# A change to a kernel

A Trainium2 kernel in raw Bass. Each change is traced through the code before it is run; then its result is given, and at the end why.

## The inputs

From the reference program:

~~~python
D_MODEL = 2048
BATCH = 1
SEQ = 256
DEPTH = 2
N_MEM = 256
EPS = 1e-6
SC_WIDTH = 1024
SC_KERNEL = 3
SSD_HEADS = 32
SSD_HEAD_DIM = 64
SSD_WIDTH = SSD_HEADS * SSD_HEAD_DIM
SSD_STATE = 128
SSD_GROUPS = 4
SSD_CONV = 4
SSD_CHUNK = 128
SSD_CONV_DIM = SSD_WIDTH + 2 * SSD_GROUPS * SSD_STATE
DT_MIN = 0.001
DT_MAX = 0.1
MLA_HEADS = 16
MLA_Q_RANK = 768
MLA_KV_RANK = 512
MLA_NOPE = 128
MLA_ROPE = 64
MLA_V = 128
MLA_WIDTH = MLA_HEADS * MLA_V
ROPE_THETA = 10000.0
Q_BLOCK = 128
MEM_HEADS = 4
MEM_HEAD_DIM = 128
MEM_WIDTH = MEM_HEADS * MEM_HEAD_DIM
EVEN_SPLITS = (SC_WIDTH, SC_WIDTH, SC_WIDTH, SC_WIDTH,
               SSD_WIDTH, SSD_CONV_DIM, SSD_HEADS, MEM_WIDTH, MEM_WIDTH)
EVEN_IN = sum(EVEN_SPLITS)
EVEN_OUT = SC_WIDTH + SSD_WIDTH + MEM_WIDTH
ODD_SPLITS = (MLA_Q_RANK, MLA_KV_RANK, MLA_ROPE, MLA_WIDTH, MEM_WIDTH, MEM_WIDTH)
ODD_IN = sum(ODD_SPLITS)
ODD_OUT = MLA_WIDTH + MEM_WIDTH
DEPTH_2 = 1
CHUNK = 64
N_MIXERS = 4
D_FF = 4 * D_MODEL
LRU_C = 8.0
def setup_inputs(seed=0):
    out = dict(first_inputs(seed))
    for name, value in second_inputs(seed + 1).items():
        if name != "x":
            out[name + "_2"] = value
    return out
def setup_inputs(seed=0):
    import zlib
    import numpy as np
    out = dict(_drawn_inputs(seed))
    spreads = {}
    factors = {'mem_norm_w': 8.0,
     'ssd_conv_b': 4.463,
     'norm1_w': 4.374,
     'mla_q_norm_w': 8.0,
     'mla_kv_norm_w': 6.811,
     'norm2_2': 3.304,
     'final_norm_2': 2.883,
     'ret_gn_gain_2': 5.112}
    for name, (base, spread) in spreads.items():
        noise = np.random.default_rng([zlib.crc32(name.encode()), seed]).standard_normal(out[name].shape)
        drawn = base * np.exp(spread * noise) if base else spread * noise
        out[name] = __import__('jax').numpy.asarray(drawn.astype(out[name].dtype))
    for name, factor in factors.items():
        out[name] = (out[name] * factor).astype(out[name].dtype)
    return out
~~~

## The kernel

This version passes the check below. Parts that the changes do not touch are left out, as marked.

~~~python
from contextlib import ExitStack
import numpy as np
import concourse.bass as bass
from concourse import mybir
P = 128
T = 256
D = 2048
EPS = 1e-6
AHEAD = 2
HALF = 8
F32 = mybir.dt.float32
F32R = mybir.dt.float32r
# ... lines 13 to 21 left out
PHASES = {
# ... lines 23 to 28 left out
    "latent_tail": ([16] * 3, 1),
    "memq": ([16] * 4, 2),
    "mla": ([6, 6, 6, 8, 4, 4, 16, 16], 8),
# ... lines 32 to 37 left out
for _b in range(FF_BLOCKS):
    PHASES[f"up{_b}"] = ([16] * 4, 4)
# ... lines 40 to 56 left out
class Count:
    def __init__(self, first, per=0, i=0):
        self.first, self.per, self.i = first, per, i
    def __call__(self, j, lead=0):
        return self.i * self.per + (self.first + j + lead)
    def slot(self, j, n):
        assert self.per % n == 0
        return (self.first + j) % n
    def half(self, j, h, lead=0):
# ... lines 66 to 69 left out
def build(nc, streams, w_dt, vecs, consts, mla_mask, ret_tab, ret_decay, pos, x, mem, out):
    ctx = ExitStack()
    with ctx:
        def sb(name, shape, dt=F32):
            return ctx.enter_context(nc.sbuf_tensor(name, shape, dt))
        def sem(name):
            return ctx.enter_context(nc.semaphore(name))
        NB = 2
        raw = sb("raw", [P, 4, 16, 128])
        w_hi = sb("w_hi", [P, 4, 8, 128], F32R)
        w_lo = sb("w_lo", [P, 4, 8, 128], F32R)
        hs = sb("hs", [P, 16, 2, T], F32R)
        ys = sb("ys", [P, 20, 2, T], F32R)
# ... lines 83 to 89 stand in the diff
        con = sb("con", [P, NCONST])
        GEN = 4610
        gen = sb("gen", [P, GEN])
        pj = ctx.enter_context(nc.psum_tensor("pj", [P, 2, 512], F32))
# ... lines 94 to 96 left out
        ident, ones, upto, after = (con[:, CONST[n][0]:CONST[n][1]] for n in ("ident", "ones", "upto", "after"))
# ... lines 98 to 112 left out
        outs_per = {"gate_out": 8, "out0": 4, "out1": 4, "ret_out_a": 4, "ret_out_b": 4, "mla": 10}
# ... lines 114 to 122 left out
        def outputs(name, i=0):
            return Count(first_out[name], outs_per.get(name, len(PHASES[name][0])) if PHASES[name][1] > 1 else 0, i)
# ... lines 125 to 130 left out
        def part(name, i, j, h):
# ... lines 132 to 135 left out
            return c, j + AHEAD, 2 * c.slot(j + AHEAD, 2) + h, k if h else 0, max(n, k + 1) if h else min(n, k)
        def cut(j, n):
            return n // 2 if j >= 2 and n <= HALF else HALF
        loaded = [sem(f"weights_loaded{s}") for s in range(4)]
        hi_ready = sem("weights_hi_ready")
# ... lines 141 to 147 stand in the diff
            y_gate dt_logits dt_exp_in dt_exp dt_ready dte_logits dte_ready x_tile x_square
            x_spilled x_loaded acc_ready stat_ready var_ready rsqrt_ready h_hi h_ready conv_begun
            conv_done conv_tanh bc_ready cb_ready cb_taken brow_ready seg_rhs seg_ready decay_ready
# ... lines 151 to 158 left out
        S = {n: sem(n) for n in names}
        block = ctx.enter_context(nc.Block())
        total_panels = p0
        def run(engine, name, body, first=0):
# ... lines 163 to 171 left out
        NORM = {"ssd": 0, "b_latent": 4, "kv": 5, "q": 6, "b_final": 7, "b_ret": 8, "ret_a": 9, "ret_b": 13, "b_mlp": 17,
                "b_out": 18}
        RES = ["gate_out", "out0", "out1", "ret_out_a", "ret_out_b"] + [f"down{b}" for b in range(FF_BLOCKS)]
# ... lines 175 to 183 left out
        res = carve(0, [256, 256])
        sq, acc = [carve(512, [256, 256]), carve(1536, [256, 256])], carve(1024, [256, 256])
        nv, ny, nt, rstd_sq = carve(1794, [258, 258, 258, 258])
        rstd_final, = carve(4352, [258])
        rstd = wdt[:].rearrange("p a b -> p (a b)")[:, 0:258]
# ... lines 189 to 206 left out
        cosT, sinT, krA, krB, latr = carve(0, [256, 256, 256, 256, 2560])
        lraw = latr.rearrange("p (a t) -> p a t", a=10)
# ... lines 209 to 225 left out
        up_t = carve(0, [256, 256, 256, 256])
# ... lines 227 to 229 left out
        def _(sp):
            def load(name, i, j, reused=True):
# ... lines 232 to 234 left out
                if reused:
                    sp.wait_ge(split_ready, c.half(j - 4, 1))
                sp.dma_start(raw[:, c.slot(j, 4), 0:sizes[j], :].rearrange("p t c -> p (t c)"),
                             streams[name][i, :, a:b]).then_inc(loaded[c.slot(j, 4)], 16)
            sp.dma_start(mem_rows, mem.rearrange("b (r p) c -> p (b r) c", p=P)).then_inc(S["mem_rows"], 16)
# ... lines 240 to 254 left out
        def _(pool):
# ... lines 256 to 261 left out
            run(pool, "mem", spill)
            pool.wait_ge(S["x_tile"], 16)
# ... lines 264 to 280 left out
            def mla_body(i):
                pool.wait_ge(evacuated, outputs("mla", i)(2, 1 + NB))
# ... lines 283 to 286 left out
            run(pool, "mla", mla_body)
# ... lines 288 to 298 left out
        def _(act):
            A = nc.scalar.activation
            def split(name, i, j, h):
                it = part(name, i, j, h)
                if it:
                    c, p, s, a, b = it
                    act.wait_ge(loaded[c.slot(p, 4)], c.filled(p))
# ... lines 306 to 315 stand in the diff
                act.drain()
                A(y, y, ACT.Exp, scale=-0.5).then_inc(S["rsqrt_ready"], 1)
            act.dma_start(vec[:], vecs).then_inc(S["tables"], 16)
# ... lines 319 to 321 left out
            def row_square(k, src, r):
                junk = hs[:, 8 * k + 4 * r:8 * k + 4 * r + 4].rearrange("p a b c -> p (a b c)")
                A(junk, src[:, r], ACT.Square, accum_out=ss[:, 2 * k + r:2 * k + r + 1])
            def row_rsqrt(k, var, rsqrt_):
# ... lines 326 to 328 left out
                A(rs4[:, 2 * k:2 * k + 2], rs4[:, 2 * k:2 * k + 2], ACT.Exp, scale=-0.5).then_inc(S[rsqrt_], 1)
            def hi_columns(g, dst, w):
                act.wait_ge(S["transposed"], g + 1)
                for u in range(2):
                    c = 2 * (g % 8) + u
                    A(dst[:, c, 0], mx[:, g % 6, T * u:T * (u + 1)], ACT.Copy, scale=V(w, c)).then_inc(S["part_hi"], 1)
# ... lines 335 to 339 left out
            for s in range(4):
                act.wait_ge(loaded[s // 2], 16)
                A(w_hi[:, s], raw[:, s // 2, HALF * (s % 2):HALF * (s % 2) + HALF], ACT.Copy).then_inc(hi_ready, 1)
            act.wait_ge(S["tables"], 48)
            for g in range(8):
                hi_columns(g, ys, "mem_norm")
# ... lines 346 to 352 stand in the diff
                        row_square(1, rows, j)
                        if j == 1:
                            act.drain().then_inc(S["x_squares"], 1)
# ... lines 356 to 363 left out
            def value_rows(i, n):
                act.wait_ge(S["v_rows"], i * 4 + n + 1)
                A(values[:, :, 128 * n:128 * n + 128], mx[:, n, 0:256].rearrange("p (m c) -> p m c", m=2),
                  ACT.Copy).then_inc(S["v_rows_taken"], 1)
            for i in range(2):
                mem_body(i)
            def gate_body(i):
                for j in range(4):
                    if j == 1:
# ... lines 373 to 379 stand in the diff
            A(dtw[2], dtw[1], ACT.Exp)
            A(ea, vec[:, VEC["a_log"][0]:VEC["a_log"][1]], ACT.Exp)
            act.drain().then_inc(S["dt_exp"], 1)
# ... lines 383 to 390 stand in the diff
            A(dte, mx[:, 1, 0:32], ACT.Exp).then_inc(S["dte_ready"], 1)
            def residual(name, ppo):
                gains, column_gain = NEXT.get(name, ([], None))
                def body(i):
                    for j in range(len(PHASES[name][0])):
# ... lines 396 to 402 stand in the diff
                                act.wait_ge(S["x_tile"], i * 4 + (RES[name] + o + 1))
                            for k, gain in enumerate(gains):
                                ins = A(sq[k][o % 2], xT[:, i * 4 + o], ACT.Square, scale=dyn(gain, i, o))
                                if k == len(gains) - 1:
                                    ins.then_inc(S["x_square"], 1)
                            if column_gain:
                                A(hs[:, i * 4 + o, 0], xT[:, i * 4 + o], ACT.Copy,
                                  scale=dyn(column_gain, i, o)).then_inc(S["h_hi"], 1)
                run(act, name, body)
            def dyn(gain, i, o):
                return 1.0 if gain is None else vec[:, bass.ds(i * 4 + (VEC[gain][0] + o), 1)]
            def mem_exp(c, heads, scores, probs, vh, values_):
                for u in range(heads):
                    A(vh[u].rearrange("p (m c) -> p m c", m=2), values_(u), ACT.Copy)
                    act.wait_ge(S["mem_shift"], c(u, 1))
                    for q in range(2):
                        A(probs[u][:, T * q:T * q + T], scores(u)[:, T * q:T * q + T], ACT.Exp, scale=MEM_SCALE,
                          bias=mstat[:, 4 * u + q:4 * u + q + 1], accum_out=mstat[:, 4 * u + 2 + q:4 * u + 3 + q])
                    act.drain().then_inc(S["mem_probs"], 1)
            def ssd_body(i):
                O = outputs("ssd", i)
                M = Count(0, 1, i)
                for j in range(12):
                    if 2 <= j <= 7:
                        w = VEC["ssd_conv"][0] + 5 * (j - 2)
                        act.wait_ge(evacuated, O(j - 1, 1 + NB))
                        A(th[j % 2], cp[j % 2][:, 0:256], ACT.Identity, scale=vec[:, bass.ds(i * 30 + w, 1)],
# ... lines 430 to 436 left out
                    if j == 5:
                        act.wait_ge(S["mem_pt"], M(0, 1))
                        A(pt_s, mx[:, 4], ACT.Copy).then_inc(S["mem_pt_copied"], 1)
                    if j == 5:
                        act.wait_ge(S["cb_ready"], i * 1 + 1)
                        A(brow, mx[:, 0, 256:384], ACT.Copy).then_inc(S["brow_ready"], 1)
# ... lines 443 to 445 left out
                    if j >= 8:
                        act.wait_ge(evacuated, O(j - 1, 1 + NB))
                        A(sz[:, j - 8], cp[j % 2][:, 3:259], ACT.Tanh, scale=0.5).then_inc(S["z_tanh"], 1)
                    if j == 10:
                        act.wait_ge(S["state_ready"], i * 1 + 1)
                        A(state, mx[:, 5], ACT.Copy).then_inc(S["state_copied"], 1)
                    if j == 11:
                        act.wait_ge(S["ssd_gated"], i * 1 + 1)
                        A(ssq, xs, ACT.Square).then_inc(S["ssd_squares"], 1)
                    split("ssd", i, j, 0)
# ... lines 456 to 462 stand in the diff
                rsqrt(i * 1 + 1, em[0][:, 0:256], em[0][:, 256:512])
            act.wait_ge(S["x_spilled"], 16)
            run(act, "ssd", ssd_body)
            residual("out0", 2)
            rsqrt(NORM["b_latent"] + 1, nv, ny)
            def copy_body(name):
# ... lines 469 to 475 stand in the diff
            act.wait_ge(S["angle_ready"], 1)
            A(sinT, ang, ACT.Sin)
            A(cosT, ang, ACT.Sin, scale=0.5)
            act.drain().then_inc(S["sin_ready"], 1)
            for j in range(3):
                if j == 2:
                    act.wait_ge(S["x_spilled"], 32)
# ... lines 483 to 489 stand in the diff
            def memq_body(i):
                O = outputs("memq", i)
                M = Count(4, 2, i)
                for j in range(4):
                    if j == 3:
                        mem_exp(M, 2, lambda u: mx[:, u], [p_m[:, 0:512], p_m[:, 512:1024]],
# ... lines 496 to 502 stand in the diff
                A(mt_m, mz_m, ACT.Tanh, scale=0.5).then_inc(S["mz_tanh"], 1)
                for u in range(2):
                    act.wait_ge(S["mem_pt"], M(u, 1))
                    A(pt_m[:, 512 * u:512 * u + 512], mx[:, 2 + u], ACT.Copy).then_inc(S["mem_pt_copied"], 1)
                split("memq", i, 3, 1)
            act.wait_ge(S["kv_loaded"], 16)
            run(act, "memq", memq_body)
            def mla_body(i):
                O = outputs("mla", i)
                for j in range(8):
                    if j == 6:
                        act.wait_ge(S["mla_shift"], i * 1 + 1)
                        for u in range(2):
                            for q, a, b in ((0, 0, 128), (1, 128, 384)):
                                k = 2 * u + q
                                e = s_[:, 384 * u + a:384 * u + b]
                                A(e, e, ACT.Exp, scale=MLA_SCALE, bias=pstat[:, k:k + 1],
                                  accum_out=pstat[:, 4 + k:5 + k])
                        act.drain().then_inc(S["mla_probs"], 1)
                    if j == 7:
                        act.wait_ge(S["mla_vt"], i * 1 + 1)
                        A(vrow_, mx[:, 2], ACT.Copy).then_inc(S["mla_vrow"], 1)
                        act.wait_ge(S["mla_pt"], i * 1 + 1)
                        A(pt_.rearrange("p (u c) -> p u c", u=2), mx[:, 3:5, 0:384],
                          ACT.Copy).then_inc(S["mla_pt_copied"], 1)
# ... lines 528 to 540 stand in the diff
            run(act, "mla", mla_body)
            residual("out1", 2)
            rsqrt(NORM["b_final"] + 1, nv, ny)
            rsqrt(NORM["b_ret"] + 1, nv, ny)
            def ret_body(name, first):
                def body(i):
                    O = outputs(name, i)
                    for j in range(12):
                        if 6 <= j <= 9:
                            n = j - 6
                            act.wait_ge(S["ret_vt"], i * 4 + (4 * first + n + 1))
                            for k in range(2):
                                ins = A(vrow_r[:, k, 128 * n:128 * n + 128], mx[:, 1 + n % 2, 128 * k:128 * k + 128],
                                        ACT.Copy, scale=rstd[:, 256 + k:257 + k],
                                        accum_out=v_sum[:, 4 * k + n:4 * k + n + 1])
                            ins.then_inc(S["ret_vrow"], 1)
                        if j == 10:
# ... lines 558 to 560 left out
                            A(kv[:, 0:1024], o_psum, ACT.Copy).then_inc(S["ret_o"], 1)
                        if j >= 9:
                            n = j - 9
                            act.wait_ge(evacuated, O(j - 1, 1 + NB))
                            A(th_r[:, T * (n % 2):T * (n % 2) + T], sg_r[:, n], ACT.Tanh,
                              scale=0.5).then_inc(S["ret_tanh"], 1)
# ... lines 567 to 573 stand in the diff
                run(act, name, body)
            for ph, first in (("ret_a", 0), ("ret_b", 4)):
                ret_body(ph, first)
                residual("ret_out" + ph[3:], 1)
            rsqrt(NORM["b_mlp"] + 1, nv, ny)
            for b in range(FF_BLOCKS):
# ... lines 580 to 586 stand in the diff
            rsqrt(NORM["b_out"] + 1, nv[:, 256:258], ny[:, 256:258])
            act.wait_ge(S["fin_scale"], 1)
            for g in range(1, 8, 2):
                act.wait_ge(S["fin_rows"], g + 1)
                A(rows[:, g // 4, 512 * (g % 4):512 * (g % 4) + 512], fin_bank(g), ACT.Copy,
                  scale=rstd[:, 256 + g // 4:257 + g // 4]).then_inc(S["fin_act"], 1)
        @block.vector
        def _(dve):
            v = nc.vector
            TT, TS, STT = v.tensor_tensor, v.tensor_scalar, v.scalar_tensor_tensor
            def split(name, i, j, h):
                it = part(name, i, j, h)
                if it:
                    c, p, s, a, b = it
# ... lines 601 to 617 stand in the diff
                dve.drain()
                return TT(dst[1], src, dst[0].bitcast(F32), ALU.subtract)
            def newton(vv, y, t, out_, s=1.0):
# ... lines 621 to 624 left out
                TS(t, t, -0.5, 1.5, ALU.mult, ALU.add)
# ... lines 626 to 629 left out
            def variance(k, bank, n, vv, a=0, b=T):
                dve.wait_ge(S["stat_ready"], k)
                TS(vv, mx[:, bank, a:b], 1.0 / n, EPS, ALU.mult, ALU.add).then_inc(S["var_ready"], 1)
# ... lines 633 to 636 left out
            v.nop().then_inc(evacuated, NB)
            def row_variance(k, squares, var):
                dve.wait_ge(S[squares], 1)
                TS(var4[:, 2 * k:2 * k + 2], ss[:, 2 * k:2 * k + 2], 1.0 / D, EPS, ALU.mult,
                   ALU.add).then_inc(S[var], 1)
# ... lines 642 to 644 left out
            def row_scale(k, src, r):
                return TS(src[:, r], src[:, r], rs4[:, 2 * k + r:2 * k + r + 1], None, ALU.mult)
            def lo_columns(g, dst, w):
                for u in range(2):
                    c = 2 * (g % 8) + u
                    dve.wait_ge(S["part_hi"], 16 * (g >= 16) + 2 * (g % 8) + 2)
                    STT(out=dst[:, c, 1], in0=mx[:, g % 6, T * u:T * u + T], scalar=V(w, c),
                        in1=dst[:, c, 0].bitcast(F32), op0=ALU.mult, op1=ALU.subtract).then_inc(S["part_taken"], 1)
# ... lines 653 to 657 left out
            for s in range(4):
                dve.wait_ge(hi_ready, s + 1)
                TT(w_lo[:, s], raw[:, s // 2, HALF * (s % 2):HALF * (s % 2) + HALF], w_hi[:, s].bitcast(F32),
# ... lines 661 to 663 left out
            def mem_body(i):
                for j in range(8):
# ... lines 666 to 669 left out
                    split("mem", i, j, 0)
                    evac("mem", i, j, keys[:, j] if j < 4 else vt[j % 2])
# ... lines 672 to 694 left out
            def gate_body(i):
# ... lines 696 to 716 left out
                STT(out=a_g, in0=u_g[:, 2:258], scalar=tap(2), in1=e_g, op0=ALU.mult, op1=ALU.add)
                split("gate", i, 3, 0)
                evac("gate", i, 3, b_g)
                split("gate", i, 3, 1)
                dve.drain()
                STT(out=e_g, in0=a_g, scalar=0.5, in1=b_g, op0=ALU.mult, op1=ALU.mult)
# ... lines 723 to 725 left out
            run(dve, "gate", gate_body)
# ... lines 727 to 729 left out
            TT(zt, mx[:, 0, 0:64].rearrange("p (c h) -> p c h", c=2),
               vec[:, b0:b0 + 32].unsqueeze(1).to_broadcast([P, 2, 32]), ALU.add)
# ... lines 732 to 736 left out
            TS(den, ex, 2.0, None, ALU.add)
# ... lines 738 to 746 left out
            for k in (13, 11, 9, 7, 5, 3):
                STT(out=pp, in0=pp, scalar=1.0 / k, in1=zz, op0=ALU.add, op1=ALU.mult)
                dve.drain()
            STT(out=pp, in0=pp, scalar=1.0, in1=s1, op0=ALU.add, op1=ALU.mult)
            TS(zt, zt, 0.0, None, ALU.max)
            dve.drain()
            STT(out=dt, in0=pp, scalar=2.0, in1=zt, op0=ALU.mult, op1=ALU.add)
            dve.drain()
            STT(out=da, in0=dt, scalar=-1.0, in1=ea.unsqueeze(1).to_broadcast([P, 2, 32]), op0=ALU.mult,
                op1=ALU.mult).then_inc(S["dt_ready"], 1)
            def residual(name, ppo, opp=1, x_all=None):
# ... lines 758 to 762 left out
                def body(i):
                    def column(gain, o):
                        return vec[:, bass.ds(i * 4 + (VEC[gain][0] + o), 1)]
                    for j in range(len(PHASES[name][0])):
                        o = j // ppo * opp
                        split(name, i, j, 0)
                        if x_all and j == len(PHASES[name][0]) - 1:
# ... lines 770 to 781 stand in the diff
                            for k in range(len(gains)):
                                TT(acc[k], acc[k], sq[k][o % 2], ALU.add)
                            if column_gain:
                                dve.wait_ge(S["h_hi"], i * 4 + (SQ[name] + o + 1))
                                STT(out=hs[:, i * 4 + o, 1], in0=xT[:, i * 4 + o], scalar=column(column_gain, o),
# ... lines 787 to 794 left out
            residual("gate_out", 1, 2)
# ... lines 796 to 811 left out
            def rope(dst, tmp):
                for h in range(4):
                    a, b = 32 * h, 32 * (h ^ 1)
                    TT(tmp[a:a + 32], dst[b:b + 32], sinT[b:b + 32], ALU.mult)
                dve.drain()
                TT(dst, dst, cosT, ALU.mult)
                dve.drain()
                ins = TT(dst, dst, tmp, ALU.add)
# ... lines 820 to 824 left out
            def ssd_body(i):
# ... lines 826 to 828 left out
                def conv(n):
                    src, t3, t2 = cp[n % 2], cv[n % 2], th[n % 2]
# ... lines 831 to 833 left out
                    STT(out=t3, in0=src[:, 1:257], scalar=w(1), in1=t2, op0=ALU.mult, op1=ALU.add)
# ... lines 835 to 837 left out
                    STT(out=t3, in0=src[:, 3:259], scalar=w(3), in1=t2, op0=ALU.mult,
                        op1=ALU.add).then_inc(S["conv_done"], 1)
                def silu(n):
                    dve.wait_ge(S["conv_tanh"], i * 6 + (n + 1))
                    dst = (bT, cT, xs[:, 0], xs[:, 1], xs[:, 2], xs[:, 3])[n]
# ... lines 843 to 862 left out
                for j in range(12):
# ... lines 864 to 900 left out
                    if j == 10:
                        dve.wait_ge(S["ydiag_ready"], i * 4 + 4)
                        d0 = VEC["ssd_d"][0]
                        for n in range(4):
                            for c in range(2):
                                w = xs[:, n, 128 * c:128 * c + 128]
                                STT(out=w, in0=w, scalar=vec[:, bass.ds(i * 4 + (d0 + n), 1)],
                                    in1=mx[:, 3 + c, 128 * n:128 * n + 128], op0=ALU.mult, op1=ALU.add)
                    if j == 11:
# ... lines 910 to 913 left out
                        TT(xs[:, :, 128:256], xs[:, :, 128:256], eqx.rearrange("p (a q) -> p a q", a=4), ALU.add)
                        dve.drain()
                        STT(out=xs_, in0=xs_, scalar=0.5, in1=sz_, op0=ALU.mult,
                            op1=ALU.mult).then_inc(S["ssd_gated"], 1)
                    split("ssd", i, j, 0)
                    evac("ssd", i, j, mq_s if j == 0 else cv0 if j == 11 else cp[(j - 1) % 2][:, 3:259])
                    split("ssd", i, j, 1)
# ... lines 921 to 923 left out
                STT(out=th0, in0=th0, scalar=1.0, in1=cv0, op0=ALU.add, op1=ALU.mult)
# ... lines 925 to 930 left out
                for n in range(4):
                    STT(out=xs[:, n], in0=xs[:, n], scalar=vec[:, bass.ds(i * 4 + (n0 + n), 1)], in1=nrm[3],
# ... lines 933 to 935 left out
            run(dve, "ssd", ssd_body)
            dve.wait_ge(S["x_loaded"], 16)
            residual("out0", 2, x_all=32)
            inverse_rms(NORM["b_latent"] + 1, 0, D, nv, ny, nt, rstd, b=258)
# ... lines 940 to 946 stand in the diff
            v.tensor_copy(tt_, pos_i)
            dve.drain()
            TS(ang, tt_, V("inv_freq"), None, ALU.mult)
            dve.drain()
            TS(kk_, ang, float(np.float32(1 / (2 * np.pi))), 12582912.0, ALU.mult, ALU.add)
            dve.drain()
            TS(kk_, kk_, -12582912.0, None, ALU.add)
# ... lines 954 to 957 left out
            for cc in (c1, c2, c3):
                dve.drain()
                STT(out=ang, in0=kk_, scalar=-cc, in1=ang, op0=ALU.mult, op1=ALU.add)
# ... lines 961 to 967 left out
            TS(cosT, cosT, -2.0, 1.0, ALU.mult, ALU.add)
            dve.drain()
            for j in range(3):
                if j == 2:
                    dve.drain().then_inc(S["latent_ready"], 1)
                split("latent_tail", 0, j, 0)
                evac("latent_tail", 0, j, lraw[:, 8 + j] if j < 2 else krA, scale=rstd[:, 0:T])
                split("latent_tail", 0, j, 1)
# ... lines 976 to 978 left out
            rope(krA, rope_t)
            v.tensor_copy(krB[64:128], krA[64:128])
            v.memset(krB[0:64], 0.0)
            dve.drain()
            v.memset(krA[64:128], 0.0).then_inc(S["krope_ready"], 1)
            dve.wait_ge(S["rsqrt_ready"], NORM["kv"] + 1)
            newton(*norm_kv)
            for c in range(4):
                STT(out=lraw[:, c], in0=lraw[:, c], scalar=V("kv_norm", c), in1=norm_kv[3], op0=ALU.mult,
                    op1=ALU.mult)
            hi_lo((lat[:, 0:4, 0], lat[:, 0:4, 1]), lraw[:, 0:4]).then_inc(S["lat_ready"], 1)
            dve.wait_ge(S["rsqrt_ready"], NORM["q"] + 1)
            newton(*norm_q)
            def normalise_q(c):
                STT(out=lraw[:, c], in0=lraw[:, c], scalar=vec[:, bass.ds(c + VEC["kv_norm"][0], 1)],
                    in1=lrstd, op0=ALU.mult, op1=ALU.mult)
                yy = lat[:, c]
                hi_lo((yy[:, 0], yy[:, 1]), lraw[:, c]).then_inc(S["lat_ready"], 1)
# ... lines 997 to 1021 left out
            def mla_body(i):
                for j in range(8):
# ... lines 1024 to 1055 left out
                    else:
                        evac("mla", i, j if j < 3 else j + 1,
                             (qn[0], qn[1], qr, None, vtm[0], vtm[1], zz_[:, 0:256])[j],
                             scale=rstd[:, 0:T] if j == 6 else None)
# ... lines 1060 to 1076 left out
            TS(nv, nv, EPS, None, ALU.add).then_inc(S["var_ready"], 1)
# ... lines 1078 to 1084 left out
            def ret_body(name, first):
                def body(i):
# ... lines 1087 to 1100 left out
                    def gated(a, b):
                        dve.drain()
                        STT(out=o_r[:, a:b], in0=o_r[:, a:b], scalar=0.5, in1=sg_r[:, a:b], op0=ALU.mult, op1=ALU.mult)
                        yy = ys[:, bass.ds(i * 4 + a, b - a)]
                        return hi_lo((yy[:, :, 0], yy[:, :, 1]), o_r[:, a:b])
                    def gate(n):
                        dve.wait_ge(S["ret_tanh"], i * 4 + (4 * first + n + 1))
                        STT(out=sg_r[:, n], in0=th_r[:, T * (n % 2):T * (n % 2) + T], scalar=1.0, in1=sg_r[:, n],
                            op0=ALU.add, op1=ALU.mult)
                    for j in range(12):
# ... lines 1111 to 1121 left out
                        if j == 9:
# ... lines 1123 to 1127 left out
                            for k in range(2):
                                ins = TS(vrow_r[:, k], vrow_r[:, k], v_mean[:, k:k + 1], None, ALU.add)
                            ins.then_inc(S["ret_vcent"], 1)
                        if j >= 9:
                            gate(j - 9)
                        if first == 0 and j % 3 == 0:
                            xo = xT[:, i * 4 + j // 3]
                            STT(out=xo, in0=xo, scalar=vec[:, bass.ds(i * 4 + (VEC["final"][0] + j // 3), 1)],
                                in1=rstd_final[:, 0:T], op0=ALU.mult, op1=ALU.mult)
                        if j == 11:
# ... lines 1138 to 1141 left out
                            for n in range(4):
                                STT(out=o_r[:, n], in0=o_r[:, n], scalar=vec[:, bass.ds(i * 4 + (g0 + n), 1)],
                                    in1=rq[:, 256:512], op0=ALU.mult, op1=ALU.mult)
                        dst = (rq[:, 0:256], rq[:, 256:512], rq[:, 0:256], rq[:, 256:512],
# ... lines 1146 to 1148 left out
                        evac(name, i, j, dst, scale=rstd[:, 0:T] if j >= 8 else None)
                        split(name, i, j, 1)
                    gate(3)
                    gated(0, 4).then_inc(S["y_ret"], 1)
                run(dve, name, body)
            for ph, first in (("ret_a", 0), ("ret_b", 4)):
# ... lines 1155 to 1172 stand in the diff
                residual(f"down{b}", 1)
            inverse_rms(NORM["b_out"] + 1, 0, D, *(w[:, 256:258] for w in (nv, ny, nt, rstd)), a=256, b=258)
            dve.drain().then_inc(S["fin_scale"], 1)
            for g in range(0, 8, 2):
                dve.wait_ge(S["fin_rows"], g + 1)
                TS(rows[:, g // 4, 512 * (g % 4):512 * (g % 4) + 512], fin_bank(g),
                   rstd[:, 256 + g // 4:257 + g // 4], None, ALU.mult).then_inc(S["fin_dve"], 1)
        @block.tensor
        def _(pe):
            mm = nc.tensor.matmul
            def panel(name, i, j, pieces, before={}):
                c, O = panels(name, i), outputs(name, i)
                s = 2 * c.slot(j, 2)
# ... lines 1186 to 1188 left out
                pe.wait_ge(split_ready, c.half(j, 0))
                for o, moving, at, opens, closes, weight in pieces:
                    k = O.slot(o, NB)
                    if opens:
                        pe.wait_ge(evacuated, O(o, 1))
                    for t, m in enumerate(moving):
                        h = int(at + t >= half_)
                        u = at + t - h * half_
                        if h and u == 0:
# ... lines 1198 to 1206 stand in the diff
                        ins.then_inc(output_ready, weight)
            def tiles(src, a, b):
                return [src[:, k] for k in range(a, b)]
            def whole(name, i, j, src, o=None):
                panel(name, i, j, [(j if o is None else o, tiles(src, 0, 16), 0, True, True, 1)])
            def transpose_to(dst, src):
                return nc.tensor.transpose(dst, src, ident)
            def columns(g):
                if g >= 6:
                    pe.wait_ge(S["part_taken"], 2 * (g - 6) + 2)
                src = mem_rows if g < 8 else rows
                for u in range(2):
                    for r in range(2):
                        c = 2 * (g % 8) + u
                        ins = transpose_to(mx[:, g % 6, T * u + 128 * r:T * u + 128 * r + 128],
                                           src[:, r, 128 * c:128 * c + 128])
# ... lines 1223 to 1227 left out
            def mem_body(i):
                O = outputs("mem", i)
                def value_rows(n):
                    pe.wait_ge(evacuated, O(4 + n, 1 + NB))
# ... lines 1232 to 1234 left out
                for j in range(8):
                    whole("mem", i, j, ys)
# ... lines 1237 to 1253 left out
            def gate_body(i):
                for j in range(4):
                    whole("gate", i, j, hs)
            pe.wait_ge(S["part_taken"], 48)
            run(pe, "gate", gate_body)
# ... lines 1259 to 1267 left out
                    panel("gate_out", i, j, [(2 * j + u, tiles(ys, 0, 8), 8 * u, True, True, 1) for u in range(2)])
# ... lines 1269 to 1271 left out
            mm(mx[:, 1, 0:32], after, da[:, 0], start=True, stop=True).then_inc(S["dte_logits"], 1)
# ... lines 1273 to 1280 left out
            def square_sum(n=1):
                square_sum.n += 1
                pe.wait_ge(S["acc_ready"], square_sum.n)
                for k in range(n):
# ... lines 1285 to 1287 left out
                    mm(mx[:, k, 0:T], ones, acc[k], start=True, stop=True).then_inc(S["stat_ready"], 1)
# ... lines 1289 to 1303 left out
            def ssd_body(i):
                O = outputs("ssd", i)
                M = Count(0, 1, i)
                def seg(r):
# ... lines 1308 to 1310 left out
                    mm(mx[:, 1 + r % 2], after, rr[r % 2], start=True, stop=True).then_inc(S["seg_ready"], 1)
# ... lines 1312 to 1319 left out
                for j in range(12):
# ... lines 1321 to 1323 left out
                    if j == 1:
                        pe.wait_ge(evacuated, O(0, 1 + NB))
# ... lines 1326 to 1352 left out
                    if j == 9:
# ... lines 1354 to 1356 left out
                        mm(mx[:, 5], brow, xdte, start=True, stop=True).then_inc(S["state_ready"], 1)
# ... lines 1358 to 1385 left out
            def memq_body(i):
                O = outputs("memq", i)
                M = Count(4, 2, i)
                for j in range(4):
                    whole("memq", i, j, hs)
                    if j == 2:
                        pe.wait_ge(evacuated, O(1, 1 + NB))
# ... lines 1393 to 1402 left out
            def mla_body(i):
                O = outputs("mla", i)
                kv_t, q_t = tiles(lat, 0, 4), tiles(lat, 4, 10)
                for j in range(8):
# ... lines 1407 to 1411 left out
                    if j == 4:
                        pe.wait_ge(S["qk_ready"], i * 1 + 1)
                        for u, kr_ in enumerate((krA, krB)):
                            for q, a, n in ((0, 0, 128), (1, 128, 256)):
                                dst = mx[:, u, a:a + n]
# ... lines 1417 to 1419 left out
                    if j in (5, 6):
                        u = j - 5
                        pe.wait_ge(evacuated, O(5 + u, 1 + NB))
# ... lines 1423 to 1448 left out
            def ret_body(name, first):
                def body(i):
                    O = outputs(name, i)
                    for j in range(12):
                        whole(name, i, j, hs)
                        if 5 <= j <= 8:
                            n = j - 5
                            pe.wait_ge(evacuated, O(4 + n, 1 + NB))
# ... lines 1457 to 1469 left out
                        if j == 9:
                            pe.wait_ge(S["ret_vcent"], i * 1 + (first + 1))
                            pe.wait_ge(S["decay_used"], i * 1 + (first + 1))
                            for n in range(4):
                                dst = mx[:, 3 + n // 2, T * (n % 2):T * (n % 2) + T]
# ... lines 1475 to 1500 left out
            pe.wait_ge(evacuated, Count(first_out[LAST])(16, NB))
# ... lines 1502 to 1510 left out
def _stream(name, inp):
# ... lines 1512 to 1516 left out
    up, down = inp["mlp_w_up_2"][0], inp["mlp_w_down_2"][0]
# ... lines 1518 to 1569 left out
def _vectors(inp):
# ... lines 1571 to 1574 left out
    for name, src in (("mem_norm", "mem_norm_w"), ("norm0", "norm0_w"), ("norm1", "norm1_w"), ("final", "final_norm_w"),
                      ("norm1_2", "norm1_2"), ("norm2_2", "norm2_2"), ("final_2", "final_norm_2"),
                      ("final_norm1_2", "final_norm_w"),
                      ("q_norm", "mla_q_norm_w"), ("kv_norm", "mla_kv_norm_w"), ("gn_gain", "ret_gn_gain_2"),
                      ("ssd_norm", "ssd_norm_w")):
        put(name, _columns(inp[src].reshape(-1)))
    gate = inp["sc_conv_w"]
# ... lines 1582 to 1630 left out
~~~

## The check

Each version is built for the chip and then run in the instruction-level simulator with its race detector on. The run must end, and the outputs must be finite and agree with the reference within bounds. A version can fail by a data race, a semaphore race, a deadlock, NaN or inf, wrong values, a read of memory that it has not written, or a refusal by the build. The simulator fills memory that was never written with NaN and refuses most reads of bytes that still belong to an earlier tile. The race detector takes semaphore waits and drains, with what follows from them, as order. Queue order serves between TensorE's matmuls and transposes, except in the row-tile case below; on another engine it does not order a compute instruction's write after an earlier compute instruction's read, whatever the distance. It also counts as data races, when nothing orders them, two engines on one PSUM bank and 32-partition quadrant, reads included; two matmuls from different row tiles of one tiling mode into one bank and quadrant; and two Pool instructions in which different Q7 cores both read or both write the same 16 partitions, the cores being counted from each operand's start partition. A wait on an engine's compute instruction covers its earlier compute instructions. Most reads of SBUF or PSUM bytes last written under another tensor's name are refused, padding included.

## Change 1, to the kernel above

~~~diff
--- before.py
+++ after.py
@@ -83,7 +83,6 @@
         lat = sb("lat", [P, 10, 2, T], F32R)
         xT = sb("xT", [P, 16, T])
         kv = sb("kv", [P, 2048])
-        half = sb("half", [P, NB, T])
         wdt = sb("wdt", [P, 16, 32])
         small = sb("small", [P, 224])
         vec = sb("vec", [P, NVEC])
@@ -141,7 +140,6 @@
         split_ready = sem("weights_split_ready")
         half_started = sem("half_started")
         output_ready = sem("output_ready")
-        half_copied = sem("half_copied")
         evacuated = sem("evacuated")
         names = """mem_rows x_rows tables mem_squares mem_var mem_rsqrt mem_scaled x_squares x_var x_rsqrt x_scaled
             transposed part_hi part_taken v_rows v_rows_taken kv_spilled kv_free kv_loaded gate_tanh
@@ -306,10 +304,8 @@
                     if h == 0 or (name in ("out0", "out1") and j % 2 == 0):
                         act.wait_ge(half_started, c.half(p - 2, h, 1))
                     A(w_hi[:, s, 0:b - a, :], raw[:, c.slot(p, 4), a:b, :], ACT.Copy).then_inc(hi_ready, 1)
-            def copy_half(name, i, o, weight=1):
-                c = outputs(name, i)
-                act.wait_ge(output_ready, c(o, 1))
-                A(half[:, c.slot(o, NB)], pj[:, c.slot(o, NB), 0:T], ACT.Copy).then_inc(half_copied, weight)
+            def panel_done(name, i, o):
+                act.wait_ge(output_ready, outputs(name, i)(o, 1))
             def rsqrt(k, v, y):
                 act.wait_ge(S["var_ready"], k)
                 A(y, v, ACT.Ln)
@@ -346,7 +342,7 @@
             def mem_body(i):
                 for j in range(8):
                     split("mem", i, j, 0)
-                    copy_half("mem", i, j)
+                    panel_done("mem", i, j)
                     split("mem", i, j, 1)
                     if i == 0 and j < 2:
                         act.wait_ge(S["x_rows"], 16)
@@ -373,7 +369,7 @@
                         act.wait_ge(evacuated, outputs("gate", i)(0, 1 + NB))
                         A(th_g, z_g, ACT.Tanh, scale=0.5).then_inc(S["gate_tanh"], 1)
                     split("gate", i, j, 0)
-                    copy_half("gate", i, j)
+                    panel_done("gate", i, j)
                     split("gate", i, j, 1)
             run(act, "gate", gate_body)
             act.wait_ge(S["dt_exp_in"], 1)
@@ -383,8 +379,8 @@
             def gate_out_body(i):
                 for j in range(4):
                     split("gate_out", i, j, 0)
-                    copy_half("gate_out", i, 2 * j)
-                    copy_half("gate_out", i, 2 * j + 1)
+                    panel_done("gate_out", i, 2 * j)
+                    panel_done("gate_out", i, 2 * j + 1)
                     split("gate_out", i, j, 1)
             run(act, "gate_out", gate_out_body)
             act.wait_ge(S["dte_logits"], 1)
@@ -396,7 +392,7 @@
                         split(name, i, j, 0)
                         if j % ppo == ppo - 1:
                             o = j // ppo
-                            copy_half(name, i, o)
+                            panel_done(name, i, o)
                         split(name, i, j, 1)
                         if j % ppo == ppo - 1:
                             if gains:
@@ -456,7 +452,7 @@
                     if 2 <= j <= 7:
                         act.wait_ge(S["conv_done"], i * 6 + (j - 1))
                         A(th[j % 2], cv[j % 2], ACT.Tanh).then_inc(S["conv_tanh"], 1)
-                    copy_half("ssd", i, j)
+                    panel_done("ssd", i, j)
                     split("ssd", i, j, 1)
                 act.wait_ge(evacuated, O(11, 1 + NB))
                 A(th0, cv0, ACT.Tanh, scale=0.5).then_inc(S["mz_tanh"], 1)
@@ -469,7 +465,7 @@
                 def body(i):
                     for j in range(len(PHASES[name][0])):
                         split(name, i, j, 0)
-                        copy_half(name, i, j)
+                        panel_done(name, i, j)
                         split(name, i, j, 1)
                 return body
             run(act, "latent", copy_body("latent"))
@@ -483,7 +479,7 @@
                     act.wait_ge(S["latent_ready"], 1)
                     A(lsq, lraw, ACT.Square).then_inc(S["latent_squares"], 1)
                 split("latent_tail", 0, j, 0)
-                copy_half("latent_tail", 0, j)
+                panel_done("latent_tail", 0, j)
                 split("latent_tail", 0, j, 1)
             rsqrt(NORM["kv"] + 1, *norm_kv[0:2])
             rsqrt(NORM["q"] + 1, *norm_q[0:2])
@@ -496,7 +492,7 @@
                                 [vh_m[:, 0:256], vh_m[:, 256:512]],
                                 lambda u: values[:, :, bass.ds(i * 256 + 128 * u, 128)])
                     split("memq", i, j, 0)
-                    copy_half("memq", i, j)
+                    panel_done("memq", i, j)
                     if j < 3:
                         split("memq", i, j, 1)
                 act.wait_ge(evacuated, O(3, 1 + NB))
@@ -528,13 +524,13 @@
                     if j != 3:
                         split("mla", i, j, 0)
                     if j == 3:
-                        copy_half("mla", i, 3)
-                        copy_half("mla", i, 4)
+                        panel_done("mla", i, 3)
+                        panel_done("mla", i, 4)
                         split("mla", i, j, 0)
                     elif j == 7:
-                        copy_half("mla", i, 8, 2)
+                        panel_done("mla", i, 8)
                     else:
-                        copy_half("mla", i, j if j < 3 else j + 1)
+                        panel_done("mla", i, j if j < 3 else j + 1)
                     split("mla", i, j, 1)
                 act.wait_ge(evacuated, O(8, 2 + NB))
                 A(zt_, zz_, ACT.Tanh, scale=0.5).then_inc(S["mla_tanh"], 1)
@@ -567,7 +563,7 @@
                         if j == 11:
                             rsqrt(i * 1 + (NORM[name] + 1), vt_r[:, 0:256], vt_r[:, 256:512])
                         split(name, i, j, 0)
-                        copy_half(name, i, j)
+                        panel_done(name, i, j)
                         split(name, i, j, 1)
                     act.wait_ge(evacuated, O(11, 1 + NB))
                     A(th_r[:, T:2 * T], sg_r[:, 3], ACT.Tanh, scale=0.5).then_inc(S["ret_tanh"], 1)
@@ -580,7 +576,7 @@
                 def up_body(i):
                     for j in range(4):
                         split(f"up{b}", i, j, 0)
-                        copy_half(f"up{b}", i, j)
+                        panel_done(f"up{b}", i, j)
                         split(f"up{b}", i, j, 1)
                 run(act, f"up{b}", up_body)
                 residual(f"down{b}", 1)
@@ -601,17 +597,16 @@
                     dve.wait_ge(hi_ready, c.half(p, h))
                     TT(w_lo[:, s, 0:b - a, :], raw[:, c.slot(p, 4), a:b, :], w_hi[:, s, 0:b - a, :].bitcast(F32),
                        ALU.subtract).then_inc(split_ready, 1)
-            def evac(name, i, o, dst, weight=1, scale=None, via=None):
+            def product(name, i, o):
                 c = outputs(name, i)
-                dve.wait_ge(half_copied, c(o, 1))
-                k = c.slot(o, NB)
+                dve.wait_ge(output_ready, c(o, 1))
+                return pj[:, c.slot(o, NB), 0:T]
+            def evac(name, i, o, dst, weight=1, scale=None):
+                src = product(name, i, o)
                 if scale is None:
-                    TT(dst, pj[:, k, T:2 * T], half[:, k], ALU.add).then_inc(evacuated, weight)
+                    v.tensor_copy(dst, src).then_inc(evacuated, weight)
                 else:
-                    via = dst if via is None else via
-                    TT(via, pj[:, k, T:2 * T], half[:, k], ALU.add)
-                    dve.drain()
-                    TT(dst, via, scale, ALU.mult).then_inc(evacuated, weight)
+                    TT(dst, src, scale, ALU.mult).then_inc(evacuated, weight)
             def hi_lo(dst, src):
                 dve.drain()
                 v.tensor_copy(dst[0], src)
@@ -770,12 +765,9 @@
                             dve.wait_ge(S["x_loaded"], x_all)
                         if j % ppo == ppo - 1:
                             for u in range(opp):
-                                if u:
-                                    dve.drain()
-                                evac(name, i, o + u, res[(o + u) % 2])
-                                dve.drain()
                                 xo = xT[:, i * n_out + (o + u)]
-                                TT(xo, xo, res[(o + u) % 2], ALU.add).then_inc(S["x_tile"], 1)
+                                TT(xo, xo, product(name, i, o + u), ALU.add).then_inc(evacuated, 1)
+                                dve.drain().then_inc(S["x_tile"], 1)
                         split(name, i, j, 1)
                         if j % ppo == ppo - 1 and gains:
                             dve.wait_ge(S["x_square"], i * 4 + (SQ[name] + o + 1))
@@ -940,7 +932,7 @@
             def latent_body(i):
                 for j in range(4):
                     split("latent", i, j, 0)
-                    evac("latent", i, j, lraw[:, i * 4 + j], scale=rstd[:, 0:T], via=(krA, krB)[j % 2])
+                    evac("latent", i, j, lraw[:, i * 4 + j], scale=rstd[:, 0:T])
                     split("latent", i, j, 1)
             run(dve, "latent", latent_body)
             dve.wait_ge(S["pos_loaded"], 16)
@@ -1155,18 +1147,15 @@
                 ret_body(ph, first)
                 residual("ret_out" + ph[3:], 1)
             inverse_rms(NORM["b_mlp"] + 1, 0, D, nv, ny, nt, rstd, b=258)
-            TT(rstd_sq, rstd, rstd, ALU.mult)
             for b in range(FF_BLOCKS):
                 def up_body(i):
                     for j in range(4):
                         split(f"up{b}", i, j, 0)
-                        evac(f"up{b}", i, j, up_t[j % 2])
+                        STT(out=up_t[j % 2], in0=product(f"up{b}", i, j), scalar=0.0, in1=rstd[:, 0:T], op0=ALU.max,
+                            op1=ALU.mult).then_inc(evacuated, 1)
                         split(f"up{b}", i, j, 1)
                         dve.drain()
-                        STT(out=up_t[2 + j % 2], in0=up_t[j % 2], scalar=0.0, in1=up_t[j % 2], op0=ALU.max,
-                            op1=ALU.mult)
-                        dve.drain()
-                        TT(up_t[2 + j % 2], up_t[2 + j % 2], rstd_sq[:, 0:T], ALU.mult)
+                        TT(up_t[2 + j % 2], up_t[j % 2], up_t[j % 2], ALU.mult)
                         yy = ys[:, i * 4 + j]
                         hi_lo((yy[:, 0], yy[:, 1]), up_t[2 + j % 2]).then_inc(S["y_up"], 1)
                 run(dve, f"up{b}", up_body)
@@ -1198,9 +1187,10 @@
                             pe.wait_ge(split_ready, c.half(j, 1))
                         if at + t in before:
                             pe.wait_ge(*before[at + t])
-                        ins = mm(pj[:, k], w_hi[:, s + h, u], m, start=opens and t == 0, stop=False)
+                        ins = mm(pj[:, k, 0:T], w_hi[:, s + h, u], m[:, 0], start=opens and t == 0, stop=False)
                         if u == 0:
                             ins.then_inc(half_started, 1 if h else started)
+                        mm(pj[:, k, 0:T], w_hi[:, s + h, u], m[:, 1], start=False, stop=False)
                         ins = mm(pj[:, k, 0:T], w_lo[:, s + h, u], m[:, 0], start=False,
                                  stop=closes and t == len(moving) - 1)
                     if closes:
~~~

### Trace

1. Hunks in order.
- Allocation: SBUF `half` and semaphore `half_copied` go.
- ACT: `copy_half` becomes `panel_done`, a bare wait on `output_ready`, in mem, gate, gate_out, residual, ssd, latent, latent_tail, memq, mla, ret and up.
- DVE: `evac` waits on `output_ready` and reads `pj[:, slot, 0:T]` through `product`; `via` and an inner drain go.
- DVE residual: `res` is bypassed and `xT` gets the PSUM product directly. `x_tile` moves to a drain.
- Latent: `via=(krA, krB)` goes.
- up: `rstd_sq` goes; relu times `rstd`, then a square.
- PE: the 512-column hi matmul becomes two 256-column matmuls into `pj[:, k, 0:T]`, followed by the w_lo one.

2. PE arithmetic. Before, columns 0:T held hi·hi + lo·hi and T:2T held hi·lo; DVE added the halves. Now all three products land in 0:T. Does the second matmul overwrite? The first has `start=opens and t == 0`, which clears the bank's bits and sets those of its columns. The next two have `start=False`, so they add, as the Trainium skill's PSUM page says. For t=1, `start=False` throughout. For a piece that continues a two-panel output (out0), `opens` is false and the sum goes on. At t=15 the w_lo matmul carries `stop`. The sum is the same apart from fp32 order. Operand `m[:, 1]` has the same form as the existing `m[:, 0]`, and 256 columns fit a bank.

3. Bank reuse. `v.nop().then_inc(evacuated, NB)` makes it 2. Output 0 needs `evacuated >= 1`, output 1 needs 2, and output 2 (slot 0 again) needs 3, which evacuation 0 gives. The count for output 8 of mla is covered: `O(8, 1)` asks first+9, and a larger PE weight only passes it. ACT no longer reads the panel outputs in `pj`, so for these outputs each bank has one writer and one reader, in turn. Slots 0 and 1 are each 512 fp32, 2 KiB, so separate banks.

4. Weight buffers. `split(..., 1)` on ACT normally has no `half_started` wait; it overwrites the second half of panel p-2. What orders it now? `panel_done` still executes `act.wait_ge(output_ready, outputs(name, i)(o, 1))` between the two splits, and that increment sits on the last matmul of the panel. For even j of out0/out1, where no output closes, the explicit wait applies. The increment of `half_started` is on the first hi matmul of a half, before the new lo matmul on the same weights. Is that early? The h=0 wait has lead 1, so it needs the following half to have started; PE's earlier matmuls are then covered, the new one included.

5. Order lost between ACT and DVE. `half_copied` also told DVE that ACT's previous reads were over. Example: ssd j=8, where ACT reads `cp[0][:, 3:259]` for tanh and DVE evacuates 9 into `cp[0]`. DVE runs `split("ssd", i, j, 0)` before `evac`, which waits `dve.wait_ge(hi_ready, c.half(p, h))`; ACT's matching copy comes after that step's reads in queue order, and a wait on an engine's compute instruction covers its earlier compute instructions. So at j=9 the tanh of j=8 is ordered first. The same chain covers ssd j=2..7 and ret. In mla at j=3 ACT's split follows `panel_done`; the j=2 second split covers ACT's earlier work, and ACT has no printed compute at j=3. DVE's mla lines there are left out.

6. `rstd` freshness. Scaled `evac` formerly drained before reading `rstd`; now it reads it at once after `inverse_rms`. Could the read race with the last newton write? The tail of `newton` is left out, but `newton(*norm_kv)` is followed directly by an STT reading `norm_kv[3]`, and the passing code ran `TT(rstd_sq, rstd, rstd)` directly after `inverse_rms`. With a detector that needs a wait or an explicit drain, both require the function to end with one. That settles latent j=0 and up j=0.

7. Residual. gate_out j=0: u=0 does TT on `xT[:, 0]`, increments `evacuated`, drains with `x_tile`; u=1 does the same for `xT[:, 1]`. The drain is after the write, so ACT's `x_tile` wait sees finished data, one increment per output as before. Earlier DVE writes of the same column: ret_a rescales `xo` at j=0,3,6,9; `gated` then drains twice before ret_out_a reads it. out0 reads DMA data behind `x_loaded`. ACT's reads are behind `x_square` and `h_hi`. For `acc`, o=1 adds onto o=0's write with the `x_tile` drain between. ACT's write of `sq[k][o % 2]` at o=2 follows `x_tile` 3, after DVE's o=0 read. Operand rule: one PSUM input only.

8. up. Old: relu(x)·x·rstd². New: (relu(x)·rstd)², equal since x=relu(x) wherever relu is nonzero. j=0: STT writes `up_t[0]`, then `dve.drain()`, then TT reads it into `up_t[2]`, and `hi_lo` drains before copying. At j=2 `up_t[0]` is rewritten after j=0's drains, and `up_t[2]` after those of j=1. PE may reuse the bank after `evacuated` on the STT, the only PSUM read.

9. Latent. `lraw` gets one write per j; `latent_ready` is on a drain before ACT squares it. Dropping the scratch writes to `krA`/`krB` leaves no printed reader short: `krA` is written by `evac("latent_tail", ..., krA)` at j=2, and `krB` by copy and memset, before PE uses them.

10. Inner drains are also lost in ret j=8..11 and mla j=6. In ret, `gate(3)` follows `ret_tanh`, which follows the evacuation, and `gated` starts with a drain. The next trip's `sg_r` writes follow the drain in `hi_lo`. Some lines of mla and ret around j=10 are left out, so a dependence on the lost drain cannot be excluded there.

11. Last trip: PE's final wait is first_out[LAST]+16+NB on `evacuated`; 16 increments plus the initial 2 meet it. Since they now sit on the `xT` adds, the wait is stronger than before. No printed use of the removed names remains.

12. Weighing: no printed line gives a fault. The riskiest access is DVE's evacuation into buffers ACT has just read, closed by the `hi_ready` wait in `split`; next is the immediate `rstd` read, closed by newton's implied trailing drain. The forecast is a pass, with some doubt for the omitted mla and ret lines.

Verdict before the run: it passes the check (chance of passing: 86 in 100).

### Result

The version passed the check. It also gave the right result on a Trainium2 chip.

## Why change 1 passed

A near version was refused by the build:

~~~text
AssertionError: scalar_tensor_tensor: in0 and in1 cannot both be in PSUM; an instruction reads at most one non-scalar input from PSUM (copy one to SBUF first)
  line 589, in build: @block.vector
  line 1163, in _: run(dve, f"up{b}", up_body)
  line 167, in run: body(i)
  line 1156, in up_body: STT(out=up_t[2 + j % 2], in0=src, scalar=0.0, in1=src, op0=ALU.max,
~~~

From that version to this one:

~~~diff
--- before.py
+++ after.py
@@ -1148,15 +1148,13 @@
                 residual("ret_out" + ph[3:], 1)
             inverse_rms(NORM["b_mlp"] + 1, 0, D, nv, ny, nt, rstd, b=258)
-            TT(rstd_sq, rstd, rstd, ALU.mult)
             for b in range(FF_BLOCKS):
                 def up_body(i):
                     for j in range(4):
                         split(f"up{b}", i, j, 0)
-                        src = product(f"up{b}", i, j)
-                        STT(out=up_t[2 + j % 2], in0=src, scalar=0.0, in1=src, op0=ALU.max,
+                        STT(out=up_t[j % 2], in0=product(f"up{b}", i, j), scalar=0.0, in1=rstd[:, 0:T], op0=ALU.max,
                             op1=ALU.mult).then_inc(evacuated, 1)
                         split(f"up{b}", i, j, 1)
                         dve.drain()
-                        TT(up_t[2 + j % 2], up_t[2 + j % 2], rstd_sq[:, 0:T], ALU.mult)
+                        TT(up_t[2 + j % 2], up_t[j % 2], up_t[j % 2], ALU.mult)
                         yy = ys[:, i * 4 + j]
                         hi_lo((yy[:, 0], yy[:, 1]), up_t[2 + j % 2]).then_inc(S["y_up"], 1)
~~~

The place closest to breaking is the squared relu in `up_body`. `product` returns `pj[:, c.slot(o, NB), 0:T]`, so the value is now read straight from PSUM. The printed instruction takes `in0=product(f"up{b}", i, j)` and `in1=rstd[:, 0:T]`: one PSUM tensor and one SBUF tensor. The square is `TT(up_t[2 + j % 2], up_t[j % 2], up_t[j % 2], ALU.mult)`, on SBUF after `dve.drain()`.

The near version had `in0=src` and `in1=src`, both PSUM. The build stopped there with "in0 and in1 cannot both be in PSUM". The deciding rule, at most one non-scalar PSUM input, is in the message. The Trainium skill's PSUM page agrees and says that the chip reads the second input as zeros without an error. The near version was not run on a chip.

The values agree, since (max(x, 0)·rstd)² equals max(x, 0)·x·rstd².

The sum behind `product` is complete in 0:T. Only the first hi matmul may carry `start`; the `m[:, 1]` and `w_lo` matmuls have `start=False` and add into it. DVE reads after `dve.wait_ge(output_ready, c(o, 1))`, and PE reuses the bank after `evacuated`.

The trace in hindsight. The forecast was right. Steps 2, 3 and 8 carry it: the accumulation, the bank turn and the algebra. The operand rule is stated only in step 7, for the residual; step 8 says "the only PSUM read" but never tests the STT's two inputs against the rule, and step 12 ranks other accesses higher.

Step 2's "At t=15 the w_lo matmul carries `stop`" holds only for pieces of 16 tiles: the code stops at `t == len(moving) - 1`, which is t=7 in gate_out. Step 10's list of lost inner drains omits latent_tail, whose `evac` is scaled too; that drain stood before the final write, so it never ordered that write for `rope`. Another false detail: step 7, "`gated` then drains twice". `gated` drains once itself and `hi_lo` twice, three in all; its conclusion stands.

Step 6 infers the left-out end of `newton`; steps 4, 5, 10 and 11 also rest partly on left-out lines (`Count.half`, the mla and ret bodies, the count of 16). The simulator pass settles the doubts of steps 6 and 10 for the check; the chip run shows only that the result was right there.

To carry over. When a change makes VectorE read matmul results directly from PSUM instead of from an SBUF copy, count the PSUM tensor inputs of each consumer, above all where one value is used as both inputs.
